# A change to a kernel

A Trainium2 kernel in Tile. Each change is traced through the code before it is run; then its result is given, and at the end why.

## The inputs

From the reference program:

~~~python
D_MODEL = 1024
BATCH = 1
SEQ = 1024
DEPTH = 1
DEC_BATCH = 1
DEC_SEQ = 1024
PAST_LEN = 128
D_MIX = D_MODEL
MLA_HEADS = 4
NOPE_DIM = 128
ROPE_DIM = 64
V_DIM = 128
QK_DIM = NOPE_DIM + ROPE_DIM
Q_LORA = 256
KV_LORA = 128
ROPE_THETA = 10000.0
Q_BLOCK = 128
MLA_WIDTH = MLA_HEADS * V_DIM
FOURIER_WIDTH = D_MIX - MLA_WIDTH
F_GROUPS = 8
F_GROUP_DIM = FOURIER_WIDTH // F_GROUPS
D_IN = Q_LORA + KV_LORA + ROPE_DIM + FOURIER_WIDTH
D_FF = int(math.ceil(8 * D_MODEL / 3 / 256) * 256)
N_MOD = 6
EPS = 1e-6
kernel_name = "hybrid_mla_fnet_adaln_encoder"
_drawn_inputs = setup_inputs
def setup_inputs(seed: int = 0) -> dict:
    key = jax.random.key(seed)
    ks = jax.random.split(key, 24)
    f32 = jnp.float32
    def nrm(k, shape, fan_in, mult=1.0):
        return jax.random.normal(k, shape, f32) * (mult * fan_in ** -0.5)
    def gain(k, shape):
        return 1.0 + 0.05 * jax.random.normal(k, shape, f32)
    return {
        "x_prompt": jax.random.normal(ks[0], (BATCH, SEQ, D_MODEL), f32),
        "x_sample": jax.random.normal(ks[1], (DEC_BATCH, DEC_SEQ, D_MODEL), f32),
        "c_prompt": jax.random.normal(ks[2], (BATCH, D_MODEL), f32),
        "c_sample": jax.random.normal(ks[3], (DEC_BATCH, D_MODEL), f32),
        "w_ada": nrm(ks[4], (DEPTH, D_MODEL, N_MOD * D_MODEL), D_MODEL, 0.5),
        "b_ada": 0.02 * jax.random.normal(ks[5], (DEPTH, N_MOD * D_MODEL), f32),
        "g_mix": gain(ks[6], (DEPTH, D_MODEL)),
        "w_in": nrm(ks[7], (DEPTH, D_MODEL, D_IN), D_MODEL),
        "g_q_lat": gain(ks[8], (DEPTH, Q_LORA)),
        "w_uq": nrm(ks[9], (DEPTH, Q_LORA, MLA_HEADS * QK_DIM), Q_LORA),
        "g_kv_lat": gain(ks[10], (DEPTH, KV_LORA)),
        "w_ukv": nrm(ks[11], (DEPTH, KV_LORA, MLA_HEADS * (NOPE_DIM + V_DIM)), KV_LORA),
        "w_four": nrm(ks[12], (DEPTH, F_GROUPS, F_GROUP_DIM, F_GROUP_DIM), F_GROUP_DIM),
        "w_out": nrm(ks[13], (DEPTH, D_MIX, D_MODEL), D_MIX),
        "g_ffn": gain(ks[14], (DEPTH, D_MODEL)),
        "w_gate": nrm(ks[15], (DEPTH, D_MODEL, D_FF), D_MODEL),
        "w_up": nrm(ks[16], (DEPTH, D_MODEL, D_FF), D_MODEL),
        "w_down": nrm(ks[17], (DEPTH, D_FF, D_MODEL), D_FF),
        "g_final": gain(ks[18], (D_MODEL,)),
    }
def setup_inputs(seed=0):
    import zlib
    import numpy as np
    out = dict(_drawn_inputs(seed))
    spreads = {}
    factors = {'b_ada': 2.799,
     'g_mix': 6.41,
     'g_q_lat': 8.0,
     'w_uq': 3.144,
     'g_kv_lat': 8.0,
     'g_ffn': 3.898}
    for name, (base, spread) in spreads.items():
        noise = np.random.default_rng([zlib.crc32(name.encode()), seed]).standard_normal(out[name].shape)
        drawn = base * np.exp(spread * noise) if base else spread * noise
        out[name] = __import__('jax').numpy.asarray(drawn.astype(out[name].dtype))
    for name, factor in factors.items():
        out[name] = (out[name] * factor).astype(out[name].dtype)
    return out
~~~

## The kernel

This version passes the check below. Parts that the changes do not touch are left out, as marked.

~~~python
import functools
import math
from contextlib import ExitStack
import numpy as np
import concourse.bass as bass
import concourse.tile as tile
from concourse import mybir
from concourse.masks import make_identity
from concourse._compat import with_exitstack
F32 = mybir.dt.float32
F32R = mybir.dt.float32r
BF16 = mybir.dt.bfloat16
# ... lines 13 to 17 left out
P = 128
D = 1024
N = 1024
NC = D // P
HEADS = 4
NOPE = 128
ROPE = 64
VD = 128
QL = 256
KVL = 128
# ... lines 28 to 34 stand in the diff
EPS = 1e-6
SCALE = 1.0 / math.sqrt(NOPE + ROPE)
NCOS = 256
NNYQ = 24
NZC = NCOS + NNYQ
NZS = 256
NCS = NZC + NZS
NTE = 258
NT = 514
@with_exitstack
def hybrid_encoder_kernel(ctx: ExitStack, tc: tile.TileContext, a: dict):
    nc = tc.nc
    here = {}
    def rd(t):
        return t.bitcast(F32)
    def split(hi, lo, src):
        here["a"] = nc.scalar.copy(hi, src).ins
        here["v"] = nc.vector.tensor_tensor(out=lo, in0=src, in1=rd(hi), op=ALU.subtract).ins
    def behind():
        st = ExitStack()
        st.enter_context(tc.issue_after(here["a"]))
        st.enter_context(tc.issue_after(here["v"]))
# ... lines 57 to 61 left out
    const = ctx.enter_context(tc.tile_pool(name="const", bufs=1))
    tiny = ctx.enter_context(tc.tile_pool(name="tiny", bufs=4))
    dram = ctx.enter_context(tc.tile_pool(name="dram", bufs=1, space=DRAM))
    ident = const.tile([P, P], F32, name="ident")
    make_identity(nc, ident)
    identr = const.tile([P, P], F32R, name="identr")
    nc.vector.tensor_copy(identr, ident)
# ... lines 69 to 72 left out
    def rstd(ms, n):
        v = tiny.tile([P, 2], F32, name="rs_v")[:, :n]
        y = tiny.tile([P, 2], F32, name="rs_y")[:, :n]
        w = tiny.tile([P, 2], F32, name="rs_w")[:, :n]
        r = tiny.tile([P, 2], F32, name="rs_r")[:, :n]
        nc.gpsimd.tensor_scalar(out=v, in0=ms, scalar1=EPS, scalar2=None, op0=ALU.add)
        nc.gpsimd.tensor_tensor(out=y, in0=v, in1=mhalf[:, :n], op=ALU.pow)
        nc.gpsimd.tensor_tensor(out=w, in0=y, in1=y, op=ALU.mult)
        nc.gpsimd.tensor_tensor(out=w, in0=w, in1=v, op=ALU.mult)
        nc.gpsimd.tensor_scalar(out=w, in0=w, scalar1=-0.5, scalar2=1.5, op0=ALU.mult, op1=ALU.add)
        here["p"] = nc.gpsimd.tensor_tensor(out=r, in0=w, in1=y, op=ALU.mult).ins
        return r
    s1 = [const.tile([P, NC], F32, name=f"s1_{s}") for s in range(2)]
    sh1 = [const.tile([P, NC], F32, name=f"sh1_{s}") for s in range(2)]
    s2 = [const.tile([P, NC], F32, name=f"s2_{s}") for s in range(2)]
    sh2 = [const.tile([P, NC], F32, name=f"sh2_{s}") for s in range(2)]
# ... lines 89 to 91 left out
    wo_d = dram.tile([P, 4, D], F32, name="wo_d")
    wm_d = [dram.tile([P, 4, D], F32, name=f"wm_d{s}") for s in range(2)]
    wn_d = [dram.tile([NNYQ, D], F32, name=f"wn_d{s}") for s in range(2)]
# ... lines 95 to 97 left out
    fo_d = [dram.tile([N, D], F32, name=f"fo_d{s}") for s in range(2)]
    x2_d = [dram.tile([N, D], F32, name=f"x2_d{s}") for s in range(2)]
    s_d = [dram.tile([7, NF // 2, P, 512], F32, name=f"s_d{s}") for s in range(2)]
    t_d = dram.tile([4, NF // 2, P, 512], F32, name="t_d")
    h2_d = [dram.tile([P, NC, N], F32, name=f"h2_d{s}") for s in range(2)]
    xs = [a["x0"], a["x1"]]
# ... lines 104 to 106 left out
    def add(out, x, y, eng):
        eng.tensor_tensor(out=out, in0=x, in1=y, op=ALU.add)
    def rows(j, u):
        return slice(512 * u + P * j, 512 * u + P * j + P)
    def mod_vecs(mr, bank, bT, gT, bcol, gi, sv, shv):
        pt = bank().rearrange("p (a b) -> p a b", a=4)
        for c in range(4):
            nc.tensor.transpose(pt[:, c, :], mr[:, c * P : (c + 1) * P], ident)
        for s in range(2):
            for j in range(2):
                nc.vector.tensor_tensor(
                    out=shv[s][:, 4 * j : 4 * j + 4], in0=pt[:, :, 32 * j + s],
                    in1=bT[:, bcol + 4 * j : bcol + 4 * j + 4], op=ALU.add)
                nc.vector.tensor_tensor(
                    out=sv[s][:, 4 * j : 4 * j + 4], in0=pt[:, :, 64 + 32 * j + s],
                    in1=bT[:, bcol + 8 + 4 * j : bcol + 12 + 4 * j], op=ALU.add)
            nc.vector.tensor_scalar(out=sv[s], in0=sv[s], scalar1=1.0, scalar2=None, op0=ALU.add)
            nc.vector.tensor_tensor(out=sv[s], in0=sv[s], in1=gT[:, gi, :], op=ALU.mult)
# ... lines 125 to 129 left out
    with ExitStack() as st:
# ... lines 131 to 134 left out
        def bank():
            return pp.tile([P, 512], F32, tag="b", name="bank")
        def xtile():
            return w2.tile([P, D], F32, tag="x", name="xt", bufs=4)
        def stile(name):
            return w.tile([P, 512], F32, tag="sk", name=name, bufs=3)
        wuqT = w.tile([P, HEADS, QL], F32, tag="hh0", name="wuqT")
# ... lines 142 to 168 left out
        def mod_mm(key, c, wt):
            if c == 0:
                mods[key] = bank()
# ... lines 172 to 174 left out
        def mod_row(key):
            mr = stile("modrow")
            nc.vector.tensor_copy(mr, mods.pop(key))
            return mr
        def fold_loads():
            wukT = w.tile([P, HEADS, KVL], F32, tag="lh", name="wukT", bufs=2)
            nc.sync.dma_start(wukT, a["wukT"])
            nc.sync.dma_start(wuqT, a["wuqT"])
            gkvr = w.tile([P, KVL], F32, tag="t1", name="gkvr", bufs=2)
# ... lines 184 to 187 left out
        def fold_q(wukT, gkvr, gq):
            for h in range(HEADS):
                ps = bank().rearrange("p (a b) -> p a b", a=4)
                for c in range(2):
                    nc.tensor.matmul(ps[:, c, :], wuqT[:, h, c * P : (c + 1) * P], wukT[:, h, :], start=True, stop=True)
                    nc.vector.scalar_tensor_tensor(
                        out=wq[:, c, h * P : (h + 1) * P], in0=ps[:, c, :], scalar=gq[:, c : c + 1], in1=gkvr,
                        op0=ALU.mult, op1=ALU.mult)
# ... lines 196 to 198 left out
        def fold_out(h, wo2, wuvT, gq):
            for g in range(2):
                gs = slice(512 * g, 512 * g + 512)
                ps = bank()
                nc.tensor.matmul(ps, wuvT[:, h, :], wo2[:, h % 2, gs], start=True, stop=True)
                so = stile("so")
                nc.vector.tensor_scalar(out=so, in0=ps, scalar1=gq[:, 2:3], scalar2=None, op0=ALU.mult)
                (nc.gpsimd if h < 2 else nc.sync).dma_start(wo_d[:, h, gs], so)
        def fold_pe(wpe, gq):
            for c in range(2):
                nc.vector.tensor_scalar(
                    out=wq[:, c, 512:768], in0=wpe[:, c, :], scalar1=gq[:, c : c + 1], scalar2=None, op0=ALU.mult)
            nc.gpsimd.dma_start(wq_d, wq)
        def small_weights():
            w4 = w.tile([P, 4, 2, GD], F32, tag="gah0", name="w4")
            nc.sync.dma_start(w4, a["w4"])
            for b in range(2):
                pr = slice(64 * b, 64 * b + 64)
                for k, op in enumerate((ALU.add, ALU.subtract)):
# ... lines 218 to 223 left out
        def extras():
# ... lines 225 to 233 left out
            for c in range(NC):
                if c + 1 < NC:
                    nxt = mod_load(c + 1, cols1, wada_tile())
# ... lines 237 to 298 left out
        def norm(k):
            s, j = pairs[k]
            ms = tiny.tile([P, 2], F32, name="ms")
            xt = []
            for u in range(2):
                t = xtile()
                nc.sync.dma_start(t, xs[s][rows(j, u), :])
                jk = w.tile([P, D], BF16, tag="junk", name="junk", bufs=1)
                nc.scalar.activation(jk, t, AF.Square, scale=1.0 / 32.0, accum_out=ms[:, u : u + 1])
                xt.append(t)
            r = rstd(ms, 2)
            for u in range(2):
                nc.vector.tensor_scalar(out=xt[u], in0=xt[u], scalar1=r[:, u : u + 1], scalar2=None, op0=ALU.mult)
            st1["x", k] = xt
        def flip(k, g):
            s, j = pairs[k]
            if g == 0:
                st1["hf", k] = w2.tile([P, NC, 2, P], F32, tag="hf", name="hf", bufs=1)
                st1["hh", k] = w.tile([P, NC, 2, P], F32R, tag=f"hh{k % 2}", name="hh")
                st1["hl", k] = w.tile([P, NC, 2, P], F32R, tag=f"hl{k % 2}", name="hl")
            hf, xt = st1["hf", k], st1["x", k]
            pt = bank().rearrange("p (c u t) -> p c u t", c=2, u=2)
            for c in range(2):
                for u in range(2):
                    cc = 2 * g + c
                    nc.tensor.transpose(pt[:, c, u, :], xt[u][:, cc * P : (cc + 1) * P], ident)
            for c in range(2):
                cc = 2 * g + c
                nc.scalar.activation(hf[:, cc], pt[:, c], AF.Identity, bias=sh1[s][:, cc : cc + 1], scale=s1[s][:, cc : cc + 1])
            gs = slice(2 * g, 2 * g + 2)
            split(st1["hh", k][:, gs], st1["hl", k][:, gs], hf[:, gs])
        def evenodd(k):
            hf = st1.pop(("hf", k))
            eo = []
            for i, op in enumerate((ALU.add, ALU.subtract)):
# ... lines 334 to 336 left out
                for g in range(2):
                    gs = slice(4 * g, 4 * g + 4)
                    nc.gpsimd.tensor_tensor(out=f[:, gs], in0=hf[:, gs, 0, :], in1=hf[:, gs, 1, :], op=op)
                    split(fh[:, gs], fl[:, gs], f[:, gs])
                eo.append((fh, fl))
            st1["eo", k] = eo
        def zproj(k, u):
            s, j = pairs[k]
            hh, hl_ = st1["hh", k], st1["hl", k]
            ti = 4 * u + j
            pz = bank()
            for c in range(NC):
                mm3(pz[:, :DZ], hh[:, c, u, :], hl_[:, c, u, :], wz_h[:, c, :], wz_l[:, c, :], c == 0, c == NC - 1)
            jk = w.tile([P, D], BF16, tag="junk", name="junk", bufs=1)
            mz = tiny.tile([P, 2], F32, name="mz")
            nc.scalar.activation(jk[:, :QL], pz[:, :QL], AF.Square, scale=1.0 / 16.0, accum_out=mz[:, 0:1])
            nc.scalar.activation(jk[:, QL : QL + KVL], pz[:, QL : QL + KVL], AF.Square, scale=1.0 / math.sqrt(KVL),
                                 accum_out=mz[:, 1:2])
            rz = rstd(mz, 2)
            sk = stile("lat")
            kp = pz[:, QL + KVL : DZ]
            t1 = w.tile([P, 2 * ROPE], F32, tag="t1", name="t1", bufs=2)
            nc.vector.tensor_tensor(out=t1[:, :64], in0=kp, in1=ropec[:, ti, :], op=ALU.mult)
            nc.vector.tensor_tensor(out=t1[:, 64:96], in0=kp[:, 32:], in1=ropes[:, ti, :32], op=ALU.mult)
            nc.vector.tensor_tensor(out=t1[:, 96:], in0=kp[:, :32], in1=ropes[:, ti, 32:], op=ALU.mult)
            for d in range(2):
                nc.gpsimd.tensor_tensor(out=sk[:, 384 + 64 * d : 448 + 64 * d], in0=t1[:, :64], in1=t1[:, 64:], op=ALU.add)
            nc.vector.tensor_scalar(out=sk[:, :QL], in0=pz[:, :QL], scalar1=rz[:, 0:1], scalar2=None, op0=ALU.mult)
            nc.vector.tensor_scalar(out=sk[:, QL : QL + KVL], in0=pz[:, QL : QL + KVL], scalar1=rz[:, 1:2],
                                    scalar2=None, op0=ALU.mult)
# ... lines 367 to 371 left out
        def latents(k, u):
            s, j = pairs[k]
            ti = 4 * u + j
            sk = st1.pop(("sk", k, u))
            pl = bank()
            for c in range(4):
                nc.tensor.transpose(pl[:, c * P : (c + 1) * P], sk[:, c * P : (c + 1) * P], ident)
# ... lines 379 to 383 left out
        def fourier_in(k, i):
# ... lines 385 to 387 left out
            pc = bank()
# ... lines 389 to 392 left out
            if i == 1 and j == 0:
                po = bank()
# ... lines 395 to 406 left out
        wuvT = w.tile([P, HEADS, KVL], F32, tag="gah1", name="wuvT")
        nc.sync.dma_start(wuvT, a["wuvT"])
        wo2 = wo_load(0, wide("hf", (P, 2, D)))
        wpe = w.tile([P, 2, HEADS * ROPE], F32, tag="lh", name="wpe", bufs=2)
# ... lines 411 to 431 left out
        mod_vecs(mod_row(0), bank, bT, gT, 0, 0, s1, sh1)
        nc.sync.dma_start(c2, a["c2"])
        wf = []
        for q in range(2):
            wf.append(wada_tile())
# ... lines 437 to 449 left out
        def pair(k):
# ... lines 451 to 455 left out
            next(more, None)
# ... lines 457 to 461 left out
            next(more, None)
            fourier_in(k, 0)
            latents(k, 1)
            next(more, None)
# ... lines 466 to 472 left out
        assert next(more, 1) == 1
        p1b.close()
# ... lines 475 to 477 left out
        def raw_tile(name):
            return wr.tile([P, NT], F32, tag="raw", name=name, bufs=8)
        raws = {}
        for k, n in enumerate((NT, 512)):
            for c in range(4):
                raws[k, c] = raw_tile("raw")
                nc.sync.dma_start(raws[k, c][:, :n], a["tcos" if k == 0 else "tsin"][:, c, :])
        tb[0] = [wr.tile([P, 4, NT], F32R, name=f"tb0{i}") for i in range(2)]
        pair(nk - 1)
# ... lines 487 to 492 stand in the diff
        lat = [(e if s == 0 else lp).tile([P, 2, N], F32R, tag=f"lat{s}{i}", name=f"lat{s}{i}") for i in range(2)]
        ckv = [e.tile([P, 8, KVL], F32R, tag=f"ckv{i}", name=f"ckv{i}", bufs=1) for i in range(2)]
        for i in range(2):
            nc.sync.dma_start(rd(lat[i]), lat_d[s][i][:, 2:4, :])
        for i in range(2):
            nc.sync.dma_start(rd(ckv[i]), ckv_d[s][i])
        S[s] = (lat, ckv)
    def load_q(s, b):
        ql = [e.tile([P, 2, 256], F32R, tag=f"ql{i}", name=f"ql{i}", bufs=2) for i in range(2)]
        for i in range(2):
            nc.sync.dma_start(rd(ql[i]), lat_d[s][i][:, 0:2, 256 * b : 256 * b + 256])
        S["q", s, b] = ql
# ... lines 505 to 521 left out
    with ExitStack() as st:
# ... lines 523 to 526 left out
        def bank2():
            return pp.tile([P, 512], F32, tag="b", name="bank")
        zh, wms = {}, {}
        def zsplit(s):
# ... lines 531 to 533 left out
            for k, src in enumerate((zc[s], zs[s])):
                for c in range(0, 4, 2):
                    split(z[k][0][:, c : c + 2], z[k][1][:, c : c + 2], src[:, c : c + 2])
# ... lines 537 to 540 left out
        def dft(s):
            z, od = zh.pop(s)
# ... lines 543 to 545 left out
            for q in (0, 2, 1):
                m = NNYQ if q == 2 else P
                sl = slice(P * q, P * q + m)
# ... lines 549 to 560 left out
                for o, v in ((slice(0, 256), pe[:m, :256]), (slice(256, 512), po[:m, :256]), (slice(512, 514), pe[:m, 256:NTE])):
                    split(ah[:, o], al[:, o], v)
                if q == 2:
                    nc.vector.tensor_scalar(out=al, in0=al, scalar1=cmask[:m, 1:2], scalar2=None, op0=ALU.mult)
                    nc.vector.scalar_tensor_tensor(out=ny, in0=rd(ah), scalar=cmask[:m, 0:1], in1=al,
                                                   op0=ALU.mult, op1=ALU.add)
            for q in range(2):
                sl = slice(P * q, P * q + P)
# ... lines 569 to 573 left out
        def prep_wm(s):
            wm = [w.tile([P, 4, D], F32R, tag=f"wm{i}", name=f"wm{i}", bufs=1) for i in range(2)]
            wn = w.tile([NNYQ, D], F32R, tag="wn", name="wn", bufs=1)
            for c in range(4):
                for g in range(2):
                    gs = slice(512 * g, 512 * g + 512)
# ... lines 580 to 582 left out
            for g in range(2):
                gs = slice(512 * g, 512 * g + 512)
# ... lines 585 to 589 left out
                nc.vector.tensor_scalar(out=wnr, in0=wnr, scalar1=cmask[:NNYQ, 3:4], scalar2=None, op0=ALU.mult)
                nc.vector.scalar_tensor_tensor(out=wn[:, gs], in0=rd(wnh), scalar=cmask[:NNYQ, 2:3], in1=wnr,
                                               op0=ALU.mult, op1=ALU.add)
            wms[s] = (wm, wn)
        def dc_prep(s, ABn):
# ... lines 595 to 600 left out
            add(cd, cd, ce, nc.vector)
# ... lines 602 to 606 left out
        def fourier_out(s, ABn, j):
            A, B, ny = ABn
            wm, wn = wms[s]
            js = slice(P * j, P * j + P)
            if j == 0:
                dl = dls.pop(s)
            for g in range(2):
                gs = slice(512 * g, 512 * g + 512)
# ... lines 615 to 624 left out
                add(ed[1], ea, pb, nc.vector)
                if j == 0:
                    pn = [bank2() for _ in range(3)]
# ... lines 628 to 631 left out
                    for q, f in enumerate((add, add, sub)):
                        f(ed[1][0:1, :], ed[1][0:1, :], pn[q][0:1, :], nc.vector)
                for u in range(2):
                    nc.sync.dma_start(fo_d[s][rows(j, u), gs], ed[u])
# ... lines 636 to 649 left out
        def mod2(c):
            if c + 3 < NC and c >= 0:
                mod2_load(c + 3)
            if c >= 0:
                if c == 0:
                    chunks["ps"] = bank2()
                wt = chunks.pop(c)
# ... lines 657 to 659 left out
        def mod2_load(c):
            chunks[c] = wa.tile([P, 4, 512], F32, tag="wada2", name="wada2", bufs=4)
            nc.sync.dma_start(chunks[c], a["w_ada"][c * P : (c + 1) * P, 3 * D : 3 * D + 2048].rearrange("p (j n) -> p j n", n=512))
        for c in range(3):
            mod2_load(c)
        for s in range(2):
            for j in (1, 2, 3, 0):
                fourier_out(s, abn, j)
                if j == 1:
                    dc_prep(s, abn)
                if s == 0:
                    n = (1, 2, 3, 0).index(j)
                    mod2(2 * n)
                    mod2(2 * n + 1)
            if s == 0:
                mr = wa.tile([P, 512], F32, name="modrow2")
                nc.vector.tensor_copy(mr, chunks.pop("ps"))
# ... lines 677 to 682 stand in the diff
                wq_h, wq_l, rc, rs = stage3_loads()
    P2.close()
    zpool.close()
    tail = ExitStack()
    tl = tail.enter_context(tc.tile_pool(name="p4", bufs=1, side="right", reuse_waits="tile"))
    tl_ps = tail.enter_context(tc.tile_pool(name="p4_ps", bufs=1, space=PSUM, side="right", reuse_waits="tile"))
    wv = [tl.tile([P, HEADS, D], F32R, tag=f"wv{i}", name=f"wv{i}") for i in range(2)]
    def gbank():
        return tl_ps.tile([P, 512], F32, tag="g", name="gb", bufs=2)
    def tbank(name, dt=F32):
        return tl_ps.tile([P, 4, P], dt, tag="t", name=name, bufs=2)
# ... lines 694 to 701 stand in the diff
        us = slice(u * P, u * P + P)
        gs = slice(512 * g, 512 * g + 512)
# ... lines 704 to 714 stand in the diff
        r = rstd(ms[:, 0:1], 1)
        nc.vector.tensor_scalar(out=xn, in0=x2, scalar1=r[:, 0:1], scalar2=None, op0=ALU.mult)
        S["xn", s, b, u] = xn
    def flip_h(s, b, u):
        r0 = (2 * b + u) * P
        xn = S.pop(("xn", s, b, u))
        for g in range(2):
            ht = tl.tile([P, 4, P], F32, tag="ht", name="ht", bufs=2)
            pt = tbank("pht")
            for c in range(4):
                nc.tensor.transpose(pt[:, c, :], xn[:, (4 * g + c) * P : (4 * g + c + 1) * P], ident)
            for c in range(4):
                cc = 4 * g + c
                nc.scalar.activation(ht[:, c, :], pt[:, c, :], AF.Identity,
                                     bias=sh2[s][:, cc : cc + 1], scale=s2[s][:, cc : cc + 1])
            nc.sync.dma_start(h2_d[s][:, 4 * g : 4 * g + 4, r0 : r0 + P], ht)
    def out_step(s, b, i):
        if i == 0:
            out_load(s, b, 0)
            out_load(s, b, 1)
        if i < 4:
            out_proj(s, b, i // 2, i % 2)
        if i in (1, 3):
            norm2(s, b, i // 2, tl)
        if i in (3, 5):
            flip_h(s, b, i // 4)
    with ExitStack() as st:
# ... lines 742 to 744 left out
        def rope_q(s, b, u):
            ql = S["q", s, b]
            ti = 2 * b + u
            us = slice(u * P, u * P + P)
            pq = gbank()
            for c in range(2):
                mm3(pq[:, :256], ql[0][:, c, us], ql[1][:, c, us], wq_h[:, c, 512:], wq_l[:, c, 512:], c == 0, c == 1)
            pv = pq[:, :256].rearrange("p (h r) -> p h r", h=HEADS)
            t1 = half("qt1").rearrange("p (k h r) -> p k h r", k=2, h=HEADS)
            cb = rc[:, ti : ti + 1, :].broadcast_to([P, HEADS, ROPE])
            sb = rs[:, ti : ti + 1, :].broadcast_to([P, HEADS, ROPE])
# ... lines 756 to 762 stand in the diff
            S["sk", s, b, u] = sk
        def rope_flip(s, b, u):
            sk = S.pop(("sk", s, b, u))
            pt = tbank("pqt", F32R)
            for h in range(HEADS):
                nc.tensor.transpose(pt[:, h, :], sk[:, h, :], identr)
            qp = w.tile([P, HEADS, P], F32R, tag="qp", name="qp", bufs=4)
            nc.scalar.copy(qp, rd(pt))
            S["qp", s, b, u] = qp
        def absorb_q(s, b, h):
            ql = S["q", s, b]
            pq = gbank()
            hs = slice(h * P, h * P + P)
# ... lines 776 to 779 left out
            S["qa", s, b, h] = qa
        def scores(s, b, h, u):
            lat = S[s][0]
            qa, qp = S["qa", s, b, h], S["qp", s, b, u]
            us = slice(u * P, u * P + P)
            ps = pp.tile([P, N], F32, tag="s", name="ps_s", bufs=2)
            for g in range(2):
                gs = slice(512 * g, 512 * g + 512)
# ... lines 788 to 793 left out
            mx = tiny.tile([P, 1], F32, name="mx")
            nb = tiny.tile([P, 1], F32, name="nb")
            sm = tiny.tile([P, 1], F32, name="sm")
            rr = tiny.tile([P, 1], F32, name="rr")
            nc.vector.tensor_reduce(out=mx, in_=ps, axis=AX.X, op=ALU.max)
            nc.vector.tensor_scalar(out=nb, in0=mx, scalar1=-SCALE, scalar2=None, op0=ALU.mult)
            p = w.tile([P, N], F32, tag="p", name="p", bufs=3)
            nc.scalar.activation(p, ps, AF.Exp, bias=nb, scale=SCALE, accum_out=sm)
            nc.vector.reciprocal(rr, sm)
            nc.vector.tensor_scalar(out=p, in0=p, scalar1=rr[:, 0:1], scalar2=None, op0=ALU.mult)
            S["p", s, b, h, u] = p
        def flip_p(s, b, h, u):
            p = S.pop(("p", s, b, h, u))
            if u == 0:
                S["pt", s, b, h] = [w.tile([P, 8, 2, P], F32R, tag=f"pt{k}", name=f"pt{k}", bufs=2) for k in range(2)]
            pth, ptl = S["pt", s, b, h]
            for g in range(2):
                pt = tbank("ppt")
                for c in range(4):
                    nc.tensor.transpose(pt[:, c, :], p[:, (4 * g + c) * P : (4 * g + c + 1) * P], ident)
                split(pth[:, 4 * g : 4 * g + 4, u, :], ptl[:, 4 * g : 4 * g + 4, u, :], pt)
        def values(s, b, h):
            ckv = S[s][1]
            pth, ptl = S.pop(("pt", s, b, h))
            if h == 0:
                S["o", s, b] = [tl.tile([P, HEADS, 256], F32R, tag=f"o{i}", name=f"o{i}", bufs=3) for i in range(2)]
            o = S["o", s, b]
            po = gbank()
            for c in range(8):
                mm3(po[:, :256], ckv[0][:, c, :], ckv[1][:, c, :], pth[:, c], ptl[:, c], c == 0, c == 7)
            split(o[0][:, h, :], o[1][:, h, :], po[:, :256])
        for u in range(2):
            rope_q(0, 0, u)
        absorb_q(0, 0, 0)
        for u in range(2):
            rope_flip(0, 0, u)
        items = [(s, b, h, u) for s in range(2) for b in range(4) for h in range(HEADS) for u in range(2)]
        nit = len(items)
        def gate_half(s, g):
            S["ga"] = e.tile([P, 512], F32, tag="gah", name="gah")
            nc.sync.dma_start(S["ga"], ga_d[32 * g + s, :].partition_broadcast(P))
        def comb_h(s, c):
            A = e.tile([P, 4, 512], F32, tag="lat00", name="hca")
            B = e.tile([P, 4, 512], F32, tag="lat01", name="hcb")
            for i in range(2):
                nc.sync.dma_start(A[:, 2 * i : 2 * i + 2, :], h2_d[s][:, c + 4 * i, :].rearrange("p (a b) -> p a b", a=2))
            a11, a21, a12, a22 = (A[:, i, :] for i in range(4))
            with tc.issue_after(here["p"]):
                add(B[:, 0, :], a21, a22, nc.gpsimd)
# ... lines 843 to 846 left out
        def wv_load(s, g):
            gs = slice(512 * g, 512 * g + 512)
            for h in range(HEADS):
# ... lines 850 to 856 left out
                nc.gpsimd.tensor_tensor(out=raw, in0=raw, in1=S["ga"], op=ALU.mult)
                if s == 0:
                    split(wv[0][:, h, gs], wv[1][:, h, gs], raw)
                else:
                    S["wv", h, g] = raw
        def wv_split(i):
            h, g = i % 4, i // 4
            gs = slice(512 * g, 512 * g + 512)
            split(wv[0][:, h, gs], wv[1][:, h, gs], S.pop(("wv", h, g)))
        todo = {k: [] for k in range(nit)}
        for g in range(2):
            todo[2 + 3 * g].append(lambda g=g: gate_half(0, g))
            todo[2 + 3 * g].append(lambda g=g: wv_load(0, g))
            todo[34 + g].append(lambda g=g: gate_half(1, g))
            todo[34 + g].append(lambda g=g: wv_load(1, g))
        for i in range(8):
# ... lines 873 to 879 stand in the diff
                nxt = items[k + 8 - k % 8] if k + 8 - k % 8 < nit else None
                i = k % 8
                if nxt is not None:
                    if i == 0:
                        load_q(*nxt[:2])
                    if i == 3 and nxt[1] == 0:
                        load_seq(nxt[0], w)
                    if i in (3, 4):
                        rope_q(*nxt[:2], i - 3)
                    if i in (5, 6):
                        rope_flip(*nxt[:2], i - 5)
                if u == 1 and k + 1 < nit:
                    absorb_q(*items[k + 1][:3])
            if 0 <= k - 1 < nit:
                flip_p(*items[k - 1])
            if 0 <= k - 3 < nit and (k - 3) % 2 == 1:
                values(*items[k - 3][:3])
            m = k - 11
            if 0 <= m < 8 * NOUT:
                out_step(*divmod(m // 8, 4), m % 8)
            for f in todo.get(k, ()):
                f()
    with ExitStack() as st:
# ... lines 903 to 909 stand in the diff
            raw = {}
            def load(i):
                k = HK[i]
                src = h2_d[s][:, HSRC[k][0] : HSRC[k][0] + 4, 512 * HSRC[k][1] : 512 * HSRC[k][1] + 512] \
                    if isinstance(HSRC[k], tuple) else hc_d[s][:, :, HSRC[k], :]
                if HSTAGE[s][i] is None:
                    raw[k] = [val() for _ in range(4)]
                    for c in range(4):
                        nc.sync.dma_start(raw[k][c], src[:, c, :])
                else:
                    t = quad(HSTAGE[s][i])
# ... lines 921 to 929 stand in the diff
                    if HSTAGE[s][i] is None:
                        for cc in range(c, c + n):
                            split(H[k][0][:, cc, :], H[k][1][:, cc, :], raw[k][cc])
                    else:
                        split(H[k][0][:, c : c + n, :], H[k][1][:, c : c + n, :], raw[k][:, c : c + n, :])
# ... lines 935 to 961 stand in the diff
        def bank():
            return pp.tile([P, 512], F32, tag="b", name="bank")
        def val():
            return w5.tile([P, 512], F32, tag="v", name="val", bufs=VALS)
        def hl(v):
            h = w5.tile([P, 512], F32R, tag="wh", name="wh", bufs=8)
            l = w5.tile([P, 512], F32R, tag="wl", name="wl", bufs=8)
            split(h, l, v)
            return h, l
        gf, first_w = None, None
        order = [fi + half * (NF // 2) for fi in range(NF // 2) for half in range(2)]
        pending = []
# ... lines 974 to 982 stand in the diff
                sub(t2, b22, t1, nc.gpsimd)
                sub(t4, b21, t2, nc.gpsimd)
                sub(t3, b22, b12, nc.gpsimd)
                return [b11, t2, b21, t3, t1, t4, b22]
            def comb_h(s, c):
                a11, a21, a12, a22 = (val() for _ in range(4))
                for t, e, u in ((a11, 0, 0), (a21, 0, 1), (a12, 4, 0), (a22, 4, 1)):
                    nc.sync.dma_start(t, h2_d[s][:, c + e, 512 * u : 512 * u + 512])
                sb = val()
                add(a22, a21, a22, nc.gpsimd)
# ... lines 993 to 997 left out
            def down_combos(f):
                wd_ = a["w_down"]
                b1 = w5.tile([P, 2, 512], F32, tag="ga", name="tdb", bufs=1)
                nc.sync.dma_start(b1, wd_[f * P : f * P + P, :].rearrange("p (a b) -> p a b", a=2))
                r2 = slice((f + NF // 2) * P, (f + NF // 2) * P + P)
                b21 = val()
                nc.sync.dma_start(b21, wd_[r2, :512])
                b22 = val()
                nc.sync.dma_start(b22, wd_[r2, 512:])
                t2 = val()
# ... lines 1008 to 1016 left out
            def prod(ps, k, wt, first):
                wh, wl = wt
                for c in range(4):
                    cs = slice(c * P, c * P + P)
# ... lines 1021 to 1023 left out
            def put_s(fi, A):
# ... lines 1025 to 1028 left out
                v1 = val()
                add(v1, a21, a22, nc.gpsimd)
                store_s(4, fi, v1, nc.gpsimd)
                sub(a21, a11, a21, nc.gpsimd)
                store_s(6, fi, a21, nc.gpsimd)
                v2 = val()
                sub(v2, v1, a11, nc.gpsimd)
                store_s(5, fi, v2, nc.gpsimd)
                v4 = val()
                sub(v4, a12, v2, nc.gpsimd)
                store_s(2, fi, v4, nc.gpsimd)
            wts = first_w or [hl(v) for v in combos(0)]
            A = {}
# ... lines 1042 to 1048 stand in the diff
                elif s == 0 and n > 0:
                    down_combos(n // 2)
# ... lines 1051 to 1057 stand in the diff
                step(0, x, 0, True)
                p1 = val()
                nc.scalar.copy(p1, x)
                if pending:
                    with behind():
                        pending.pop(0)()
                step(1, y, 5, True)
                u2 = val()
                add(u2, y, p1, nc.vector)
                step(2, x, 1, False)
                sg = val()
                nc.scalar.activation(sg, x, AF.Silu)
                step(3, y, 6, False)
                u3 = val()
                add(u3, y, p1, nc.vector)
                step(4, z, 4, True)
                add(u3, z, u3, nc.vector)
                step(5, y, 3, False)
                add(p1, y, p1, nc.vector)
                nc.scalar.activation(p1, p1, AF.Silu)
                nc.vector.tensor_tensor(out=u3, in0=p1, in1=u3, op=ALU.mult)
                step(6, z, 2, False)
                add(u2, z, u2, nc.vector)
                nc.vector.tensor_tensor(out=u2, in0=sg, in1=u2, op=ALU.mult)
# ... lines 1082 to 1086 left out
                wts = nxt
            put_s(*late)
            ga = w5.tile([P, D], F32, tag="ga", name="ga2", bufs=1)
            if gf is None:
                gf = w5.tile([P, D], F32, name="gf")
# ... lines 1092 to 1096 left out
            def put_next(f):
                next(prep1, None)
            wd = a["w_down"]
            def bsrc(k, f):
                r1 = slice(f * P, f * P + P)
                r2 = slice((f + NF // 2) * P, (f + NF // 2) * P + P)
                return {0: wd[r1, :512], 1: wd[r2, :512], 2: wd[r2, 512:], 3: t_d[0, f], 4: t_d[1, f], 5: t_d[2, f], 6: t_d[3, f]}[k]
            def prod2(ps, k, first, last, hook=None):
                for f in range(NF // 2):
                    if f % 2 == 0:
                        raw2 = w.tile([P, 2, 2, 512], F32, tag=f"X{f // 2 % 2}", name="draw", bufs=1)
# ... lines 1108 to 1110 left out
                    ah, al = hl(raw[:, 0, :])
                    bh, bl = hl(raw[:, 1, :])
                    for t in range(4):
                        tt = slice(t * P, t * P + P)
                        mm3(ps[t], ah[:, tt], al[:, tt], bh, bl, first and f == 0, last and f == NF // 2 - 1, not first)
                    if hook is not None:
                        hook(f)
            def resid(v, t, g, ps, s=s, ga=ga):
                gs = slice(512 * g[1], 512 * g[1] + 512)
                r0 = 512 * g[0] + P * t
                xr = val()
                nc.sync.dma_start(xr, x2_d[s][r0 : r0 + P, gs])
                nc.vector.tensor_tensor(out=v, in0=(v if ps is None else ps), in1=ga[:, gs], op=ALU.mult)
                add(v, v, xr, nc.gpsimd)
            def rows_out(v0, v1, half, todo_r, gap, s=s, resid=resid):
                ms, rr = {}, {}
                def squares(t):
                    m = tiny.tile([P, 2], F32, name="ms3")
                    mt = tiny.tile([P, 1], F32, name="mt3")
                    jk = val()
                    nc.scalar.activation(jk, v0[t], AF.Square, scale=1.0 / 32.0, accum_out=m[:, 0:1])
                    nc.scalar.activation(jk, v1[t], AF.Square, scale=1.0 / 32.0, accum_out=m[:, 1:2])
                    add(mt, m[:, 0:1], m[:, 1:2], nc.gpsimd)
                    rr[t] = rstd(mt, 1)
                def store(t):
                    r0 = 512 * half + P * t
                    for g, v in enumerate((v0[t], v1[t])):
                        gs = slice(512 * g, 512 * g + 512)
                        nc.vector.scalar_tensor_tensor(out=v, in0=v, scalar=rr[t][:, 0:1], in1=gf[:, gs],
                                                       op0=ALU.mult, op1=ALU.mult)
                        nc.sync.dma_start(ys[s][r0 : r0 + P, gs], v)
# ... lines 1142 to 1149 left out
            X = [bank() for _ in range(4)]
            Y = [bank() for _ in range(4)]
            prod2(X, 0, True, True)
            p1 = [val() for _ in range(4)]
            for t in range(4):
                nc.scalar.copy(p1[t], X[t])
            prod2(Y, 5, True, True, put_next)
            u2 = [val() for _ in range(4)]
            for t in range(4):
                add(u2[t], Y[t], p1[t], nc.vector)
            prod2(X, 1, False, True, put_next)
            c11 = [val() for _ in range(4)]
            for t in range(4):
                resid(c11[t], t, (0, 0), X[t])
            prod2(Y, 6, False, True, put_next)
            u3 = [val() for _ in range(4)]
            for t in range(4):
                add(u3[t], Y[t], p1[t], nc.vector)
            Z = [bank() for _ in range(4)]
            prod2(Z, 4, True, True)
            for t in range(4):
                add(u3[t], Z[t], u3[t], nc.vector)
                resid(u3[t], t, (1, 1), None)
            for _ in prep1:
                pass
            prod2(Y, 3, False, True)
            for t in range(4):
                add(p1[t], Y[t], p1[t], nc.vector)
            steps = rows_out(p1, u3, 1, lambda resid, t, v=p1: resid(v[t], t, (1, 0), None), 2)
            def out_next(f):
                if steps:
                    with behind():
                        steps.pop(0)()
            prod2(Z, 2, False, True, out_next)
            if s == 0:
                first_w = [hl(v) for v in combos(0)]
            for t in range(4):
                add(u2[t], Z[t], u2[t], nc.vector)
# ... lines 1188 to 1197 left out
def _constants():
    slots = _slots()
# ... lines 1200 to 1206 left out
    cc = np.arange(GD)
    ch = np.cos(2 * np.pi * cc[:, None] * l[None, :] / GD) / 256.0
    ch[:, 0] *= 0.5
    sh = np.sin(2 * np.pi * cc[:, None] * l[None, :] / GD) / 256.0
    sh[:, 0] = np.cos(np.pi * cc) / 256.0
# ... lines 1212 to 1233 left out
def _layout(i):
    slots = _slots()
# ... lines 1236 to 1238 left out
    uq = w_uq.reshape(QL, HEADS, NOPE + ROPE)
    ukv = w_ukv.reshape(KVL, HEADS, NOPE + VD)
# ... lines 1241 to 1247 left out
    wgu = np.stack([sq["w_gate"], sq["w_up"]]).reshape(2, NC, P, NF, P).transpose(0, 3, 2, 1, 4)
# ... lines 1249 to 1279 left out
~~~

## The check

Each version is built for the chip and then run in the instruction-level simulator with its race detector on. The run must end, and the outputs must be finite and agree with the reference within bounds. A version can fail by a data race, a semaphore race, a deadlock, NaN or inf, wrong values, a read of memory that it has not written, or a refusal by the build. The simulator fills memory that was never written with NaN and refuses most reads of bytes that still belong to an earlier tile. Tile gives a tile its slot at its first write; tiles of one tag take their slots in the order in which the code first writes them, while other ready work may be reordered; a deadlock over slots is found when the kernel is built. The race detector takes semaphore waits and drains, with what follows from them, as order. Queue order serves between TensorE's matmuls and transposes, except in the row-tile case below; on another engine it does not order a compute instruction's write after an earlier compute instruction's read, whatever the distance. It also counts as data races, when nothing orders them, two engines on one PSUM bank and 32-partition quadrant, reads included; two matmuls from different row tiles of one tiling mode into one bank and quadrant; and two Pool instructions in which different Q7 cores both read or both write the same 16 partitions, the cores being counted from each operand's start partition. A wait on an engine's compute instruction covers its earlier compute instructions. Most reads of SBUF or PSUM bytes last written under another tensor's name are refused, padding included.

## Change 1, to the kernel above

~~~diff
--- before.py
+++ after.py
@@ -28,7 +28,7 @@
 DZ = QL + KVL + ROPE
 G = 8
 GD = 64
-NOUT = 5
+NOUT = 6
 VALS = 18
 FF = 2816
 NF = FF // P
@@ -487,6 +487,9 @@
         for c in range(4):
             split(tb[0][0][:, c, :], tb[0][1][:, c, :], raws[0, c])
     S = {}
+    def add_x(s, b):
+        bs = slice(256 * b, 256 * b + 256)
+        nc.gpsimd.dma_start(fo_d[s][bs, :], xs[s][bs, :], accum_op=ALU.add)
     def half(name):
         return e.tile([P, 512], F32, tag="hv", name=name, bufs=2)
     def load_seq(s, lp=None):
@@ -677,6 +680,8 @@
                 abn = dft(1)
                 prep_wm(1)
                 mod_vecs(mr, bank2, bT, gT, 24, 1, s2, sh2)
+                for b in range(4):
+                    add_x(0, b)
                 early.close()
                 E3 = ExitStack()
                 e = E3.enter_context(tc.tile_pool(name="p3e", bufs=1, side="left", reuse_waits="tile"))
@@ -694,8 +699,7 @@
     def out_load(s, b, u):
         r0 = (2 * b + u) * P
         x2 = tl.tile([P, D], F32, tag="x2", name="x2", bufs=2)
-        nc.sync.dma_start(x2, xs[s][r0 : r0 + P, :])
-        nc.gpsimd.dma_start(x2, fo_d[s][r0 : r0 + P, :], accum_op=ALU.add)
+        nc.sync.dma_start(x2, fo_d[s][r0 : r0 + P, :])
         S["x2", s, b, u] = x2
     def out_proj(s, b, u, g):
         o, x2 = S["o", s, b], S["x2", s, b, u]
@@ -704,11 +708,11 @@
         pm = gbank()
         for h in range(HEADS):
             mm3(pm, o[0][:, h, us], o[1][:, h, us], wv[0][:, h, gs], wv[1][:, h, gs], h == 0, h == HEADS - 1)
-        add(x2[:, gs], x2[:, gs], pm, nc.vector)
+        here["v"] = nc.vector.tensor_tensor(out=x2[:, gs], in0=x2[:, gs], in1=pm, op=ALU.add).ins
     def norm2(s, b, u, pool):
         r0 = (2 * b + u) * P
         x2 = S.pop(("x2", s, b, u))
-        nc.sync.dma_start(x2_d[s][r0 : r0 + P, :], x2)
+        (nc.gpsimd if (s, b) == (1, 2) else nc.sync).dma_start(x2_d[s][r0 : r0 + P, :], x2)
         ms = tiny.tile([P, 2], F32, name="ms2")
         xn = pool.tile([P, D], F32, tag="xn", name="xn", bufs=1)
         nc.scalar.activation(xn, x2, AF.Square, scale=1.0 / 32.0, accum_out=ms[:, 0:1])
@@ -756,7 +760,7 @@
             nc.vector.tensor_tensor(out=t1[:, 0], in0=pv, in1=cb, op=ALU.mult)
             nc.vector.tensor_tensor(out=t1[:, 1, :, :32], in0=pv[:, :, 32:], in1=sb[:, :, :32], op=ALU.mult)
             nc.vector.tensor_tensor(out=t1[:, 1, :, 32:], in0=pv[:, :, :32], in1=sb[:, :, 32:], op=ALU.mult)
-            nc.gpsimd.tensor_tensor(out=t1[:, 0], in0=t1[:, 0], in1=t1[:, 1], op=ALU.add)
+            here["p"] = nc.gpsimd.tensor_tensor(out=t1[:, 0], in0=t1[:, 0], in1=t1[:, 1], op=ALU.add).ins
             sk = w.tile([P, HEADS, P], F32R, tag="sk", name="qsk", bufs=2)
             nc.scalar.copy(sk[:, :, :64], t1[:, 0])
             nc.vector.tensor_tensor(out=sk[:, :, 64:], in0=t1[:, 0], in1=rd(sk[:, :, :64]), op=ALU.subtract)
@@ -873,7 +877,15 @@
             todo[39 + i // 2].append(lambda i=i: wv_split(i))
         for c in range(4):
             todo[44 + 4 * c].append(lambda c=c: comb_h(0, c))
+            todo[3 + 2 * c].append(lambda c=c: add_x(1, c))
+        for u in range(2):
+            todo[60 + u].append(lambda u=u: out_load(1, 2, u))
         for k in range(nit + 4):
+            if k >= nit:
+                i = k - nit
+                out_proj(1, 2, i // 2, i % 2)
+                if i == 1:
+                    norm2(1, 2, 0, tl)
             if k < nit:
                 s, b, h, u = items[k]
                 scores(s, b, h, u)
@@ -903,7 +915,7 @@
         w = st.enter_context(tc.tile_pool(name="p5", bufs=1, reuse_waits="tile"))
         HK = (0, 5, 1, 6, 4, 3, 2)
         HSRC = {0: (0, 0), 1: (4, 0), 3: (4, 1), 4: 0, 5: 1, 6: 2, 2: 3}
-        HSTAGE = (("H20", "H21", "H30", "H31", "X0", "X1", "X0"), ("H20", "H21", "H30", "H31", "H30", "H20", None))
+        HSTAGE = (("H20", "H21", "H30", "H31", "X0", "H20", "X0"), ("H20", "H21", "H30", "H31", "H30", "H20", None))
         def quad(tag, dt=F32):
             return w.tile([P, 4, 512], dt, tag=tag, name=tag, bufs=1)
         def prep_h(H, s, n):
@@ -921,9 +933,13 @@
                     for c in (0, 2):
                         nc.sync.dma_start(t[:, c : c + 2, :], src[:, c : c + 2, :])
                     raw[k] = t
-            ahead = 6 if s == 0 else 2
+            ahead = 5 if s == 0 else 2
             for i in range(ahead):
                 load(i)
+                if s == 0 and i == 0:
+                    x3_load()
+            if s == 0:
+                yield
             for i, k in enumerate(HK):
                 H[k] = [quad(f"H{k}{j}", F32R) for j in range(2)]
                 for c in range(0, 4, n):
@@ -935,27 +951,54 @@
                     yield
                 if ahead <= i + 2 < len(HK):
                     load(i + 2)
+        def x3_load():
+            t = quad("X1").rearrange("p a b -> p (a b)")
+            for u in range(2):
+                x2 = t[:, D * u : D * u + D]
+                nc.sync.dma_start(x2, fo_d[1][(6 + u) * P : (7 + u) * P, :])
+                S["x2", 1, 3, u] = x2
+        def norm3(u):
+            x2 = S["x2", 1, 3, u]
+            nc.gpsimd.dma_start(x2_d[1][(6 + u) * P : (7 + u) * P, :], x2)
+            ms = tiny.tile([P, 2], F32, name="ms2")
+            jk = tl.tile([P, HEADS * 256], F32, tag="o0", name="jk", bufs=3)
+            nc.scalar.activation(jk, x2, AF.Square, scale=1.0 / 32.0, accum_out=ms[:, 0:1])
+            r = rstd(ms[:, 0:1], 1)
+            nc.vector.tensor_scalar(out=x2, in0=x2, scalar1=r[:, 0:1], scalar2=None, op0=ALU.mult)
+        def flip2(b, xn, bankf, htf):
+            for g in range(4):
+                pt = bankf().rearrange("p (c u t) -> p c u t", c=2, u=2)
+                for c in range(2):
+                    for u in range(2):
+                        nc.tensor.transpose(pt[:, c, u, :], xn[u][:, (2 * g + c) * P : (2 * g + c + 1) * P], ident)
+                ht = htf().rearrange("p (c t) -> p c t", c=2)
+                for c in range(2):
+                    cc = 2 * g + c
+                    nc.scalar.activation(ht[:, c, :], pt[:, c].rearrange("p u t -> p (u t)"), AF.Identity,
+                                         bias=sh2[1][:, cc : cc + 1], scale=s2[1][:, cc : cc + 1])
+                nc.sync.dma_start(h2_d[1][:, 2 * g : 2 * g + 2, 256 * b : 256 * b + 256], ht)
         H = {}
         xb = tail.enter_context(tc.tile_pool(name="p4x", bufs=1, side="right", reuse_waits="tile"))
         prep = prep_h(H, 0, 2)
-        ops = [(b, i) for b in range(NOUT - 4, 4) for i in range(4)]
-        for n in range(len(ops) + 5):
-            if n < len(ops):
-                b, i = ops[n]
-                if i == 0:
-                    out_load(1, b, 0)
-                    out_load(1, b, 1)
-                out_proj(1, b, i // 2, i % 2)
-                if i % 2:
-                    norm2(1, b, i // 2, xb if i == 3 else tl)
-                next(prep, None)
-                if n % 4 == 0:
+        next(prep)
+        norm2(1, 2, 1, xb)
+        def prep_step(n):
+            with tc.issue_after(here["v"]):
+                for _ in range(n):
                     next(prep, None)
-            m = n - 3
-            if 0 <= m < len(ops) and m % 2:
-                flip_h(1, ops[m][0], ops[m][1] // 2)
-        for _ in prep:
-            pass
+        rgu0 = None
+        for n in range(4):
+            out_proj(1, 3, n // 2, n % 2)
+            if n % 2:
+                norm3(n // 2)
+            prep_step(3 if n < 2 else 2)
+            if n == 1:
+                flip2(2, [S.pop(("xn", 1, 2, u)) for u in range(2)], lambda: tbank("pht").rearrange("p a b -> p (a b)"),
+                      lambda: tl.tile([P, 512], F32, tag="ht", name="ht", bufs=2))
+                rgu0 = w.tile([P, 2, 1024], F32, tag="H21", name="rgu0", bufs=1)
+                for i in range(2):
+                    nc.sync.dma_start(rgu0[:, i, :], a["wgu"][i, 0])
+        tail.close()
         tail.close()
         w5 = st.enter_context(tc.tile_pool(name="p5b", bufs=1, side="right", reuse_waits="tile"))
         pp = st.enter_context(tc.tile_pool(name="p5_ps", bufs=8, space=PSUM, reuse_waits="tile"))
@@ -974,9 +1017,12 @@
         for s in range(2):
             def combos(n):
                 f = order[n]
-                r = w.tile([P, 2, 1024], F32, tag=f"X{n % 2}", name="rgu", bufs=1)
-                for i in range(2):
-                    nc.sync.dma_start(r[:, i, :], a["wgu"][i, f])
+                if s == 0 and n == 0:
+                    r = rgu0
+                else:
+                    r = w.tile([P, 2, 1024], F32, tag=f"X{n % 2}", name="rgu", bufs=1)
+                    for i in range(2):
+                        nc.sync.dma_start(r[:, i, :], a["wgu"][i, f])
                 b11, b21, b12, b22 = r[:, 0, :512], r[:, 0, 512:], r[:, 1, :512], r[:, 1, 512:]
                 t1, t2, t3, t4 = val(), val(), val(), val()
                 sub(t1, b12, b11, nc.gpsimd)
@@ -1042,7 +1088,7 @@
             late = None
             for n, f in enumerate(order):
                 cur, nxt = wts, []
-                src = combos(n + 1) if n + 1 < NF else None
+                src = combos(n + 1) if n + 1 < NF and (s, n) != (0, 0) else None
                 if late is not None:
                     put_s(*late)
                     late = None
@@ -1051,7 +1097,14 @@
                     if n % 4 == 1 and n < 20:
                         comb_h(1, n // 4 - 1) if n >= 5 else None
                 def step(j, ps, k, first):
+                    nonlocal src
                     prod(ps, k, cur[j], first)
+                    if s == 0 and n == 0:
+                        next(prep, None)
+                        if j == 2:
+                            flip2(3, [S.pop(("x2", 1, 3, u)) for u in range(2)], bank, val)
+                            src = combos(1)
+                            nxt.extend(hl(src[i]) for i in range(j))
                     if src is not None:
                         nxt.append(hl(src[j]))
                 x, y, z = bank(), bank(), bank()
~~~

### Trace

1. The diff, hunk by hunk.
   - `NOUT` goes from 5 to 6.
   - `add_x` is new: a Pool accumulate DMA from `xs[s]` into `fo_d[s]`, 256 rows at a time. It is called for s=0 before `early.close()` and for s=1 at `todo[3 + 2 * c]`.
   - `out_load` becomes one load of `fo_d`.
   - `out_proj` records `here["v"]`, and `rope_q` records `here["p"]`.
   - `norm2` stores block (1,2) from Pool.
   - The attention loop gains `out_load(1, 2, u)` at k=60 and 61, and `out_proj(1, 2, ...)` at k=64 to 67.
   - `HSTAGE[0][5]` goes from X1 to H20, `ahead` from 6 to 5, and one extra yield is added.
   - `x3_load`, `norm3` and `flip2` are new (tags X1, o0, ht; PSUM tags t and b).
   - `rgu0` is a new tile under tag H21; `tail.close()` appears twice.
   - `combos` uses `rgu0` if `s == 0 and n == 0`.
   - `step` drives `prep`, `flip2(3, ...)` and a delayed `combos(1)`.

2. `add_x`. Is a DRAM accumulate legal, and is it ordered? The Trainium skill's DMA page puts accumulation on GpSimd only and asks for a completion wait beside any other access of the same bytes. `add_x` issues from `nc.gpsimd`. All `fourier_out(0, ...)` writes are traced before `add_x(0, b)`, and the s=1 writes precede the attention loop. `fo_d` is a pool tile, so Tile tracks the write, accumulate and load. Four calls cover rows 0 to 1023 once each. It closes.

3. `NOUT = 6`. `m = k - 11` runs below 48, so k=11 to 58. Block 0 starts at k=11, and its last `values` ran at k=10. Block (1,1) holds items 40 to 47; its last `values` is at k=50 and `out_step` starts at k=51. Block (1,2) holds items 48 to 55, finishes at k=58, and is used at k=64 to 67. Item 63 gets its `values` at k=66, before `out_proj(1, 3, ...)`.
   - Tag o has three slots. `o(1,3)`, at k=60, follows `o(1,0)`, last read at k=46. The two `jk` tiles then follow `o(1,1)` and `o(1,2)`, both read by then.
   - Tag x2 has two slots. The loads at k=60 and 61 follow the block (1,1) tiles, finished by `norm2` at k=52 and 54. The order closes.

4. `norm2` for (1,2). At k=65 `norm2(1, 2, 0, tl)` takes the one xn slot, whose last holder was flipped at k=56. The second half goes to `xb`. Both are popped by `flip2(2, ...)` before the close. The second `tail.close()` finds an empty `ExitStack` and does nothing.

5. `prep` counted by hand. With n=2 there are two yields per `i`, after one initial yield. `next(prep)` loads stages 0 to 4 (H20, H21, H30, H31, X0) and the X1 tile.
   - n=0, three steps: i=0 both halves, i=1 first half.
   - n=1, three steps: i=1 second half, i=2 both halves. The H21 stage (k=5) is now fully read, so `rgu0` can follow it.
   - n=2: i=3 both halves.
   - n=3: `load(5)` into H20, whose stage was read at i=0, then i=4 both halves.
   - In `step`: j=0 runs `load(6)` into X0 and i=5 first half; j=1 its second half; j=2 and j=3 build `H[2]`.
   
   `H[3]` is first used at j=5 and `H[2]` at j=6, so the operands exist in time.

6. X1 and the banks. The X1 tile is loaded from `fo_d[1]` rows 768 to 1023, summed into by `out_proj(1, 3, ...)`, stored and scaled in `norm3`, and transposed in `flip2(3, ...)`. `combos(1)` takes X1 right after. At j=2 x and y hold two of eight banks, the flip takes four, and z takes one later. `nxt.extend` adds entries 0 and 1 and the append adds entry 2, so order is kept. `nonlocal src` finds the kernel function's `src`. No fault here.

7. H21 over its life. The tag has `bufs=1`. Its holders in code order are the stage of k=5, `rgu0`, `H[2][1]` (written at j=2 and j=3), and then the s=1 stage and `H[2][1]`. Is every read of `rgu0` made before `H[2][1]` is written? The first reader is `wts = first_w or [hl(v) for v in combos(0)]`, before the loop. That one is in time.

8. Is `combos(0)` called again? Yes. Near the end of the s=0 trip stands `if s == 0:` with `first_w = [hl(v) for v in combos(0)]`, meant to prepare the first weights for s=1. There `s` is still 0, since `combos` reads the loop variable, and n is 0. The new test `if s == 0 and n == 0: r = rgu0` is therefore true a second time. Before the change this call loaded a fresh X0 tile. Now it reads the old `rgu0`, whose only slot was to pass to `H[2][1]` long before.

9. What does that second read do? A tile's release depends on all its accessors, the late `sub` and `hl` included. So `H[2][1]`, at step j=2 of n=0, can get the slot only after the late `combos(0)` has read `rgu0`.
   
   That late code needs new `val()` slots and `wh`/`wl` slots. Those tags are first written in code order, behind the tiles of the whole s=0 trip. Most of those tiles come from the n=0 `step(6, z, 2, False)` onwards, which reads `H[2]`. So `H[2][1]` waits for the release of `rgu0`, its release waits for the late reads, and these wait for work that needs `H[2][1]`. The cycle closes on one SBUF slot.

10. Could reordering dissolve it? The late `hl` tiles use tag wh with 8 buffers, after 22 groups of seven per pass and the `prod2` tiles. First writes of one tag cannot overtake each other, and the 8 slots empty only as the products are computed. The n=0 product for k=2 reads `H[2]`. No order of ready work satisfies it. Were the slot handed over anyway, the late read would meet another tile's bytes, which would be a refused read instead.

11. Remaining places. `prep_step` takes `here["v"]` from the `out_proj` traced before it, so its edges point backwards. `comb_h(0, c)` at k=44 to 56 likewise points at an earlier Pool instruction. Neither adds a cycle.

12. Weighing. The double use of `rgu0` is certain on every schedule, and it arises while the kernel is built, ahead of any simulated access. The forecast is a slot deadlock at build; a stale-tile read is the less likely form of the same fault.

Verdict before the run: it deadlocks (chance of passing: 4 in 100).

### Result

The version deadlocked.

~~~text
DeadlockException: Deadlock detected!
Tile rgu_9104 (needed by I-9105, InstDMACopy from kernel.py::1025) is waiting for a slot of tag 'X0' of pool 'p5' (bufs=1); all of that tag's slots are held by X0_8928.
Tile tdb_9424 (needed by I-9425, InstDMACopy from kernel.py::1047) is waiting for a slot of tag 'ga' of pool 'p5b' (bufs=1); all of that tag's slots are held by tdb_9115.
Tile H20_12684 (needed by I-12685, InstDMACopy from kernel.py::934) is waiting for a slot of tag 'H20' (without tag= or offset=, a tile's tag is its name) of pool 'p5' (bufs=1); all of that tag's slots are held by H20_8965.
Tile H30_12790 (needed by I-12791, InstDMACopy from kernel.py::934) is waiting for a slot of tag 'H30' (without tag= or offset=, a tile's tag is its name) of pool 'p5' (bufs=1); all of that tag's slots are held by H30_8931.
Tile H21_8966 (needed by I-8968, InstTensorTensor from kernel.py::52) is waiting for a slot of tag 'H21' (without tag= or offset=, a tile's tag is its name) of pool 'p5' (bufs=1); all of that tag's slots are held by rgu0_8807.
Tile rgu_9568 (needed by I-9569, InstDMACopy from kernel.py::1025) is waiting for a slot of tag 'X1' of pool 'p5' (bufs=1); all of that tag's slots are held by rgu_9259.
If the tiles on a line above must be live at the same time, raise bufs= for their tag or give some of them another tag.
  line 1328, in kernel: with _tile.TileContext(nc) as tc:
~~~

## Trying a fix

Steps 7 to 9 found it: `H21_8966` waits on `rgu0_8807`, kept live by the second `combos(0)`. The waits for X0, X1, ga, H20 and H30 likely follow from it. The guard must hold only for the first call; `gf` is None only then.

~~~diff
--- before.py
+++ after.py
@@ -1018,5 +1018,5 @@
             def combos(n):
                 f = order[n]
-                if s == 0 and n == 0:
+                if gf is None and n == 0:
                     r = rgu0
                 else:
~~~

The first call sees `gf` as None and takes the early load; the call for `first_w` comes after `gf` is assigned and loads a fresh X0 tile, as before the change. So `rgu0` is released before `H[2][1]`, and no new tile is needed at once. What remains is a hidden fault: a slot cycle around `flip2(3, ...)`, the `jk` tiles or `norm3`, or a race at the pool changeover. A pass is more likely than not. Chance of passing: 77 in 100.

The patched version passed the check.

The pass confirms that the second `combos(0)` held the slot; the patched version was not run on a chip. The patch removes the late reader of `rgu0` and keeps the early load. "`gf` is None only then" is false: `gf` stays None through the s=0 loop, and `n == 0` excludes those calls. Storing `rgu0` in `S` and popping it at first use would also serve.

## Why change 1 failed

A tag with `bufs=1` passes to its next tile only after the last accessor of the present one, and tiles of a tag are first written in code order. The second rule comes from the check's statement; the message agrees with the first. Before the change each `combos(0)` loaded a tile of its own under tag X0, so the late call added no reader to a tile in H21.

On a chip. The build stops while the instructions are being ordered, so no program exists and nothing reaches a chip.

The trace in hindsight. The forecast was right. Step 8 decided it, with steps 7 and 9 for the H21 pair. The route in steps 9 and 10 through `val()` and the wh and wl slots is likely but not named: no printed line waits on tag v, wh or wl. The result settles the doubt left in step 12 between a build deadlock and a stale read. The patched version also passed with the hand counts of steps 3 and 5 unchanged.

To carry over. When a prefetched tile replaces a load inside a helper, list every call that meets the helper's condition, late calls for the next pass included. A late read holds the slot of its tile; if that read itself has to wait for work that needs the next tile of a single-buffered tag, the two wait for each other.
